# A change to a kernel

A Trainium2 kernel in raw Bass. Each change is traced through the code before it is run; then its result is given, and at the end why.

## The inputs

From the reference program:

~~~python
D_MODEL = 1024
BATCH = 1
SEQ = 512
DEPTH = 1
D_MIX = D_MODEL
D_LRU = D_MIX // 2
D_CONV = D_MIX - D_LRU
LRU_HEADS = 8
LRU_HEAD_DIM = D_LRU // LRU_HEADS
LRU_CONV_WIDTH = 4
LRU_C = 8.0
LRU_A_MIN = 0.9
LRU_A_MAX = 0.999
CONV_GROUPS = 8
CONV_GROUP_DIM = D_CONV // CONV_GROUPS
CONF_KERNEL = 31
PEER_HEADS = 8
PEER_N_KEYS = 128
PEER_N_EXPERTS = PEER_N_KEYS ** 2
PEER_D_QUERY = 256
PEER_HALF = PEER_D_QUERY // 2
PEER_TOPK = 16
PEER_BLOCK = 128
EPS = 1e-6
DEPTH_2 = 2
N_A_LAYERS = (DEPTH_2 + 1) // 2
N_B_LAYERS = DEPTH_2 - N_A_LAYERS
HEAD_DIM = 64
N_HEADS = D_MODEL // HEAD_DIM
N_KV = 4
GQA_R = N_HEADS // N_KV
KV_DIM = N_KV * HEAD_DIM
NUM_BUCKETS = 32
MAX_DISTANCE = 2048
CMP_BLOCK = 32
CMP_STRIDE = 16
CMP_HIDDEN = 256
SEL_BLOCK = 64
SEL_TOPN = 8
SEL_Q_CHUNK = 16
FORCE_BONUS = 100.0
WIN = 256
BAND_BLOCK = 128
DILATIONS = ((128, 1), (512, 4), (2048, 16))
N_DIL = len(DILATIONS)
FFN_HIDDEN = -(-8 * D_MODEL // (3 * 256)) * 256
RMS_EPS = 1e-6
def setup_inputs(seed=0):
    out = dict(first_inputs(seed))
    for name, value in second_inputs(seed + 1).items():
        if name != "x":
            out[name + "_2"] = value
    return out
def setup_inputs(seed=0):
    import zlib
    import numpy as np
    out = dict(_drawn_inputs(seed))
    spreads = {}
    factors = {'lru_b_rg': 6.112,
     'lru_b_ig': 5.395,
     'beta_lru': 2.999,
     'beta_conv': 2.772,
     'a_b_gate_2': 3.275,
     'a_pe_k_2': 8.0,
     'kv_norm_2': 4.103}
    for name, (base, spread) in spreads.items():
        noise = np.random.default_rng([zlib.crc32(name.encode()), seed]).standard_normal(out[name].shape)
        drawn = base * np.exp(spread * noise) if base else spread * noise
        out[name] = __import__('jax').numpy.asarray(drawn.astype(out[name].dtype))
    for name, factor in factors.items():
        out[name] = (out[name] * factor).astype(out[name].dtype)
    return out
~~~

## The kernel

This version passes the check below. Parts that the changes do not touch are left out, as marked.

~~~python
from contextlib import ExitStack
import numpy as np
import concourse.bass as bass
from concourse import mybir
P = 128
ALU = mybir.AluOpType
ACT = mybir.ActivationFunctionType
F32 = mybir.dt.float32
F32R = mybir.dt.float32r
I32 = mybir.dt.int32
U32 = mybir.dt.uint32
AX_X = mybir.AxisListType.X
T = 512
TT = T // P
D = 1024
DK = D // P
# ... lines 17 to 20 left out
PH, NKEY, TOPK = 8, 128, 16
SLOTS = PH * TOPK
HP = 2 * PH
NH, DH, NKV = 16, 64, 4
GR = NH // NKV
FK = 2816 // P
NBUCKET = 32
NCMP = (T - 32) // 16 + 1
CMP_POS = 32
# ... lines 30 to 46 left out
VEC = {}
_at = 0
for _name, _n in (("mix_g", DK), ("lru_w", LRU_TAPS * LK), ("lru_b", LK), ("b_rg", 2 * LK), ("b_ig", 2 * LK),
                  ("lam", 2 * LK), ("conf_w", CONF_TAPS * LK), ("conf_b", LK), ("conf_g", LK), ("conf_nb", LK),
                  ("beta_lru", LK), ("beta_conv", LK), ("ffn_g", DK), ("fin1_g", DK), ("a_mix_g", DK),
                  ("b_mix_g", DK), ("a_ffn_g", DK), ("b_ffn_g", DK), ("kv_g", DK), ("fin2_g", DK)):
    VEC[_name] = _at
# ... lines 54 to 60 stand in the diff
_u = _o = 0
for _name, _n, _k in STREAM:
    FIRST_UNIT[_name], FIRST_TILE[_name] = _u, _o
    _u += _n
    _o += _n // 2 if _k == 11 else _n
ARENA = 32000
# ... lines 67 to 80 stand in the diff
class Steps:
    def __init__(self, eng, sem):
        self.eng, self.sem, self.base, self.k = eng, sem, 0, 0
    def do(self, ins):
        ins.then_inc(self.sem, 1)
# ... lines 86 to 94 left out
        self.s, self.start, self.end, self.per = steps, start, end, per
    def __enter__(self):
        self.before = self.s.base, self.s.k
# ... lines 98 to 105 left out
def program(nc, t):
    with ExitStack() as ctx:
        def sb(name, shape, dtype=F32):
            return ctx.enter_context(nc.sbuf_tensor(name, shape, dtype))
        def sem(name):
            return ctx.enter_context(nc.semaphore(name))
        ps = ctx.enter_context(nc.psum_tensor("ps", [P, 8, 512], F32))
# ... lines 113 to 116 left out
        sq = sb("sq", [P, DK, T])
        rstd = sb("rstd", [P, T])
        std = sb("std", [P, T])
        ring = sb("ring", [P, RING, 11 * P])
        vec = sb("vec", [P, NVEC])
        consts = sb("consts", [P, NCONST])
        held = sb("held", [P, 7])
        in_gain, first_gain2 = sb("in_gain", [P, DK]), sb("first_gain2", [P, DK])
# ... lines 125 to 129 left out
        arena = sb("arena", [P, ARENA])
        rows_dram = nc.dram_tensor("bias_rows", (NH, ROWLEN), F32).ap()
        ident = consts[:, 0:P]
# ... lines 133 to 136 left out
        eps = consts[:, 4 * P + TOPK:4 * P + TOPK + 1]
        flip = consts[:, 4 * P + TOPK + 1:5 * P + TOPK + 1]
        center = consts[:, 5 * P + TOPK + 1:]
        class Region:
            def __init__(self, at=0):
                self.at = at
            def take(self, *shape):
                size = int(np.prod(shape))
                ap = arena[:, self.at:self.at + size]
                self.at += size
                assert self.at <= ARENA, self.at
                names = "abcd"[:len(shape)]
                if len(shape) > 1:
                    ap = ap.rearrange(f"p ({' '.join(names)}) -> p {' '.join(names)}",
                                      **dict(zip(names[:-1], shape[:-1])))
                return ap
# ... lines 153 to 160 left out
        def bank(b):
            return ps[:, b, :]
# ... lines 163 to 179 left out
        low = e.take(4, 2 * D)
        qT = low[:, 3, :].rearrange("p (a b) -> p a b", b=T)
        q_first = low[:, 3, :].rearrange("p (a b) -> p a b", b=P)
        skT = e.take(HP, NKEY)
# ... lines 184 to 204 left out
        proj = a.take(20, T)
        vtok = a.take(2, TT, 256)
        hg = a.take(2, 2, 2, 2 * NCMP)
# ... lines 208 to 233 stand in the diff
        n_hi, n_lo = rounded("n_hi", n_at, DK, T), rounded("n_lo", sq_at, DK, T)
        at = [arena_at + 4 * f.at + 4 * x for x in (0, FK * T)] + [arena_at + 4 * (ARENA - 11 * P * x) for x in (4, 2)]
# ... lines 236 to 255 left out
        w_landed = [sem(f"w_landed{j}") for j in range(RING)]
        unit_done = sem("unit_done")
        tile_drained = sem("tile_drained")
        split_hi, split_lo = sem("split_hi"), sem("split_lo")
        n_split_hi, n_split_lo = sem("n_split_hi"), sem("n_split_lo")
        square_ready, square_added, mean_done, root_done = (sem(x) for x in (
            "square_ready", "square_added", "mean_done", "root_done"))
# ... lines 263 to 269 stand in the diff
        sigb_ready, glu_ready, xc_ready = sem("sigb_ready"), sem("glu_ready"), sem("xc_ready")
        gates_ready, gates_read, a_ready, w_ready, root_ready = (sem(x) for x in (
# ... lines 272 to 284 left out
        def stream(pe, name, rhs):
            _, units, kt = next(s for s in STREAM if s[0] == name)
# ... lines 287 to 304 left out
        def split_rests(pool, name):
            _, units, kt = next(s for s in STREAM if s[0] == name)
            with pool.Fori(0, units // RING) as i:
                for j in range(RING):
                    pool.wait_ge(split_hi, split_units[name] + RING * i + j + 1)
                    pool.tensor_tensor(w_lo[:, j % 2, 0:kt * P], ring[:, j, 0:kt * P], w_hi[:, j % 2, 0:kt * P],
                                       ALU.subtract).then_inc(split_lo, 1)
        def act_stage(act, name, feed=(), first=None, drain=None, unroll=False):
            _, units, kt = next(s for s in STREAM if s[0] == name)
            u0, rounds = FIRST_UNIT[name], units // RING
            def hi(i, no):
                j = no % RING
                act.wait_ge(w_landed[j], 16 * (u0 // RING + 1 + i + no // RING))
                act.wait_ge(unit_done, u0 + RING * i + no - 1)
                act.copy(w_hi[:, j % 2, 0:kt * P], ring[:, j, 0:kt * P]).then_inc(split_hi, 1)
            def body(i, drain, last=False):
                for j in range(RING):
                    if not last or j + 2 < RING:
                        hi(i, j + 2)
                    if drain:
                        drain(i, j)
            for x in range(2):
                if feed:
                    feed[x]()
                hi(0, x)
            if feed:
                feed[2]()
            body(0, first)
            if unroll:
                for i in range(1, rounds - 1):
                    body(i, drain)
            else:
# ... lines 337 to 343 stand in the diff
        def split_high(act, name, k):
            act.activation(n_hi[:, k, :], hs[k], ACT.Copy, scale=GAIN[name][:, k:k + 1]).then_inc(n_split_hi, 1)
        def split_low(dve, name, k):
            dve.wait_ge(n_split_hi, split_tiles[name] + k + 1)
            dve.scalar_tensor_tensor(out=n_lo[:, k, :], in0=hs[k], scalar=GAIN[name][:, k:k + 1], in1=n_hi[:, k, :],
                                     op0=ALU.mult, op1=ALU.subtract).then_inc(n_split_lo, 1)
# ... lines 350 to 376 left out
        def split_unit(pe, name, i, j, hi, lo, first=None, read=None):
            _, units, kt = next(s for s in STREAM if s[0] == name)
            o0, c0, two = FIRST_TILE[name], split_units[name], kt == 11
            if two and j % 2 == 0:
                pe.wait_ge(tile_drained, o0 + 2 * i + j // 2 - 1)
            elif not two:
                wait_tile(pe, o0 + RING * i + j)
            pe.wait_ge(split_lo, c0 + RING * i + j + 1)
            passes = [(k, w, r) for k in range(kt) for w, r in ((w_hi, hi), (w_hi, lo), (w_lo, hi))]
            if first:
                passes = ([(k, w, hi) for k in range(kt) for w in (w_hi, w_lo)] + [(k, w_hi, lo) for k in range(kt)])
            for no, (k, w, r) in enumerate(passes):
                x, cols = k + kt * (j % 2) if two else k, slice(k * P, (k + 1) * P)
                if first and w is w_hi:
                    pe.wait_ge(n_split_hi if r is hi else n_split_lo, split_tiles[first] + k + 1)
                mm = pe.matmul(bank(j // 2 if two else j), w[:, j % 2, cols], r[:, x, :],
                               start=no == 0 and not (two and j % 2),
                               stop=no == len(passes) - 1 and not (two and not j % 2))
                if read and no % 3 == 2 and k < kt - 1:
                    mm.then_inc(read, 1)
            mm.then_inc(unit_done, 1)
        def stream_split(pe, name, hi, lo, start=0, end=None):
            _, units, kt = next(s for s in STREAM if s[0] == name)
            with pe.Fori(start, units // RING if end is None else end) as i:
                for j in range(RING):
                    split_unit(pe, name, i, j, hi, lo)
        def unit_full(eng, name, i, j):
            eng.wait_ge(unit_done, FIRST_UNIT[name] + RING * i + j + 1)
        def add_residual(dve, name, ks=range(DK)):
# ... lines 406 to 427 left out
        ex_ready, ex_done, ids_ready = (sem(x) for x in ("ex_ready", "ex_done", "ids_ready"))
        uv_landed = [sem(f"uv_landed{p}") for p in range(ALL_PAIRS)]
        dots_ready, gel_ready, diag_ready, uv_used = (sem(x) for x in ("dots_ready", "gel_ready", "diag_ready", "uv_used"))
        acc_ready = sem("acc_ready")
        acc_turned, peer_added = sem("acc_turned"), sem("peer_added")
# ... lines 433 to 440 stand in the diff
        REST_FROM, REST_TO = 5, 63
        QUERY_STEPS = HP * DK
        def query_steps(no):
            if not REST_FROM <= no < REST_TO:
# ... lines 445 to 450 stand in the diff
        ALL_SCORES = PH + 2 * PH
        def place_of(no):
# ... lines 453 to 464 stand in the diff
                if x == 0:
                    pe.wait_ge(tile_drained, QO - 1 if hd < 2 else QO + 2 * (hd - 1))
                pe.wait_ge(w_landed[u % RING], 16 * ((QU + u) // RING + 1))
                for k in range(DK):
                    if u == 0:
                        pe.wait_ge(ffn_ready, k + 1)
                    mm = pe.matmul(ps[:, 2 + hd % 2, P * x:P * x + P], ring[:, u % RING, k * P:(k + 1) * P], n[:, k, 0:P],
# ... lines 472 to 539 left out
            def turn_sum(tt):
                for q in range(2):
# ... lines 542 to 544 left out
                    for j in range(4):
                        tr = pe.transpose(ps[:, 5 + q, P * j:P * j + P], acc[q][:, P * j:P * j + P], ident)
                    tr.then_inc(acc_turned, 1)
            def bias_row(c):
                if c == 0:
                    pe.wait_ge(rel_in, 16)
                    pe.wait_ge(rel_neg, 1)
                pe.wait_ge(onehot_in, 16 * (c // 4 + 1))
# ... lines 553 to 560 stand in the diff
                    bias_row(BIAS_AT.index(no))
                if no < HP - 2 * HEADS_FIRST:
# ... lines 563 to 565 left out
                for step in query_steps(no):
                    rest_query(*divmod(step, DK))
# ... lines 568 to 578 stand in the diff
                act.wait_ge(peer_added, 2 * (TT - 1))
            if k >= 2:
                act.wait_ge(square_added, x - 3)
            dst = sums_a[:, 2 + which if k else which, 0:EARLY]
            if which:
                act.activation(dst, h[:, k, 0:EARLY], ACT.Square, scale=col("fin1_g", k)).then_inc(square_ready, 1)
# ... lines 585 to 595 left out
        def peer_act(act):
# ... lines 597 to 643 left out
            def gelu(no):
# ... lines 645 to 647 left out
                act.activation(gel[:, p, :], dots[:, p, :], ACT.Gelu_apprx_tanh,
                               scale=tok_scale[:, tt:tt + 1]).then_inc(gel_ready, 1)
            def keep_row(c):
                act.wait_ge(row_ready, c + 1)
# ... lines 652 to 658 stand in the diff
                    size = min(HALF_ROWS, ROWLEN - HALF_ROWS * x)
                    act.dma_start(rows_dram[:, HALF_ROWS * x:HALF_ROWS * x + size],
                                  rowbuf[0:NH, 0:size]).then_inc(rows_stored, 16)
            def keep_sum(tt):
                for q in range(2):
                    act.wait_ge(uv_used, TILE_GROUPS * (tt + 1))
# ... lines 665 to 670 stand in the diff
                if no in (4, 6):
                    keep_first_scores(HEADS_FIRST + no // 2 - 2)
# ... lines 673 to 677 left out
                    keep_rest_scores(REST_SCORES[no - 1])
                if hd + 2 < TT * ROUNDS and g == 4:
# ... lines 680 to 685 stand in the diff
                    keep_row(BIAS_AT.index(no - 1))
            keep_sum(TT - 1)
        def retrieve(dve, step, tt, i):
            dve.wait_ge(scores_drained, i + 1 if tt == 0 else PH + 2 * (i + 1))
# ... lines 690 to 770 left out
        def peer_dve(dve, step):
# ... lines 772 to 777 left out
            def add_sum(tt):
                for q in range(2):
                    dve.wait_ge(acc_turned, 2 * tt + q + 1)
                    part = h[:, 4 * q:4 * q + 4, P * tt:P * tt + P]
                    dve.tensor_tensor(part, ps[:, 5 + q, :].rearrange("p (a b) -> p a b", a=4), part,
                                      ALU.add).then_inc(peer_added, 1)
            for no in range(ALL_GROUPS):
                tt, hd, g = no // TILE_GROUPS, no // GROUPS, no % GROUPS
                dot_products(dve, no)
                if hd + 2 < TT * ROUNDS:
                    if g == 0:
                        parts = retrieve(dve, step, *divmod(hd + 2, ROUNDS))
                    next(parts)
# ... lines 791 to 797 stand in the diff
            early_add(dve, 2 * DK - 1)
            add_sum(TT - 1)
        def peer_pool(pool):
            pool.wait_ge(ylru_ready, LK)
            pool.dma_start(skT, t["sub_keys"]).then_inc(sk_in, 16)
            def gather(no):
# ... lines 804 to 809 left out
                if no % GROUPS == 0:
                    pool.wait_ge(ids_ready, no // GROUPS + 1)
                for r in range(PAIR):
                    pool.indirect_dma_start(uvrow[p][r], None, t["peer_uv"],
                                            bass.IndirectOffsetOnAxis(ap=expert_id[:, tt, slot + r:slot + r + 1], axis=0)
# ... lines 815 to 828 stand in the diff
            for j in range(RING):
                split_unit(pe, f"{l}_up", 0, j, n_hi, n_lo, first=None if j else f"{l}_ffn")
# ... lines 831 to 833 left out
            pe.wait_ge(tile_drained, FIRST_TILE[f"{l}_up"] + 2 * FK)
# ... lines 835 to 1136 left out
        def attn_tables(sp, L):
# ... lines 1138 to 1140 left out
            for it in range(8):
# ... lines 1142 to 1144 left out
                if L is LA:
                    sp.dma_start(tabA[:, x, :, 0:512], toeplitz(head, "sel", 512)).then_inc(L.tab_in[x], 16)
                    sp.dma_start(tabA[:, x, :, 512:896], toeplitz(head, "win", 384)).then_inc(L.tab_in[x], 16)
                else:
                    sp.dma_start(tabB0[x], toeplitz(head, "dil0", 256)).then_inc(L.tab_in[x], 16)
                    sp.dma_start(tabB[:, x, :, 0:512], toeplitz(head, "dil1", 512)).then_inc(L.tab_in[x], 16)
                    sp.dma_start(tabB[:, x, :, 512:1024], toeplitz(head, "dil2", 512)).then_inc(L.tab_in[x], 16)
        wg_in, w1_in, w2_in, pe_in, tcmp_in = (sem(x) for x in ("wg_in", "w1_in", "w2_in", "pe_in", "tcmp_in"))
        gl_ready, gl_biased, gate_ready, vt_turned, vt_copied, cin_ready, hc_ready, hg_ready, cmp_ready, cmp_copied = (
# ... lines 1154 to 1173 stand in the diff
            if scale is None:
                dve.tensor_tensor(to.rearrange("p o t -> p (o t)"), bank(j), rstd[:, :], ALU.mult).then_inc(tile_drained, 1)
            else:
                src, by = (x.rearrange("p (a t) -> p a t", a=TT)[:, :, ::-1] for x in (bank(j), rstd[:, :]))
                dve.scalar_tensor_tensor(out=to.rearrange("p o (a t) -> p (o a) t", a=TT), in0=src, scalar=scale, in1=by,
                                         op0=ALU.mult, op1=ALU.mult).then_inc(tile_drained, 1)
        def drain_units(dve, name, dst, start, end, scale=None):
# ... lines 1181 to 1216 stand in the diff
                for tile in range(2):
                    pe.matmul(ps[64 * half:64 * half + 64, 4, 0:62], w2[:, 0, tile, :], hg[:, 0, tile, half, :],
                              start=tile == 0, stop=tile == 1)
            for g in range(NKV):
                u, half = divmod(g, 2)
                for tile in range(2):
                    mm = pe.matmul(ps[0:NCMP, 5, 64 * g:64 * g + 64], hg[:, 1, tile, half, NCMP * u:NCMP * u + NCMP],
                                   w2[:, 1, tile, :], start=tile == 0, stop=tile == 1)
            mm.then_inc(cmp_ready, 1)
            pe.wait_ge(gate_ready, 1)
            pe.wait_ge(vt_copied, 4)
# ... lines 1228 to 1266 stand in the diff
            step.settle()
            step.do(dve.tensor_tensor(last, last, spread(first_gain2[:, :], P), ALU.mult))
            step.settle()
            dve.tensor_reduce(sums_a[:, 1, EARLY:T], last.rearrange("p k t -> p t k"), AX_X, ALU.add).then_inc(square_added, 1)
            first_rstd, ratio = sums_a[:, 2, :], sums_a[:, 3, :]
            dve.wait_ge(root_done, MEANS["a_mix"])
# ... lines 1273 to 1276 left out
            dve.wait_ge(mean_done, MEANS["a_mix"] + 1)
            dve.tensor_tensor(ratio, ratio, bank(5), ALU.mult).then_inc(ratio_ready, 1)
            dve.wait_ge(root_done, MEANS["a_mix"] + 1)
            step.do(dve.reciprocal(rstd[:, :], std[:, :]))
# ... lines 1281 to 1290 stand in the diff
                    for ab in range(2):
                        ins = dve.tensor_tensor(
                            cin[64 * ab:64 * ab + 64, kv, 2 * (g % 2) + g // 2, :].rearrange("p (b c) -> p b c", c=16),
# ... lines 1294 to 1325 stand in the diff
            for x in range(8):
# ... lines 1327 to 1333 stand in the diff
                split_unit(pe, "kv", 0, j, n_hi, n_lo, first=None if j else "kv")
                if j == 0:
# ... lines 1336 to 1341 left out
            pe.wait_ge(tile_drained, FIRST_TILE["kv"] + 12)
            turn_values(pe, kvB, (6, 8, 10), 3, vt_turned_b, vt_copied_b)
            stream_split(pe, "b_q", n_hi, n_lo, start=1)
            pe.wait_ge(tile_drained, FIRST_TILE["b_q"] + 24)
# ... lines 1346 to 1384 left out
            pool.wait_ge(tile_drained, FIRST_TILE["b_q"] + 24)
# ... lines 1386 to 1390 left out
        def _(sp):
            def load_x(k):
                sp.dma_start(h[:, 2 * k:2 * k + 2, :], t["x"][:, 2 * k:2 * k + 2, :]).then_inc(x_in[k], 16)
            for name, units, kt in STREAM:
                u0 = FIRST_UNIT[name]
                if name == "a_out":
                    layer_a_sp(sp)
# ... lines 1398 to 1404 stand in the diff
                            sp.wait_ge(row_ready, 4)
# ... lines 1406 to 1412 stand in the diff
                    sp.dma_start(ring[:, j, 0:kt * P],
                                 t[name][bass.ds(RING * i + j, 1)].rearrange("u p c -> p (u c)")).then_inc(w_landed[j], 16)
# ... lines 1415 to 1422 left out
                if name == "w_out":
                    for j in range(RING):
                        load(0, j, False)
                    for j in range(RING):
# ... lines 1427 to 1437 stand in the diff
                        load(i, j, False)
            for k in range(0, DK, 2):
                sp.wait_ge(n_ready, k + 1)
                sp.dma_start(t["out"][:, k:k + 1, :], n[:, k:k + 1, :]).then_inc(out_done, 16)
            sp.wait_ge(out_done, 16 * DK)
        @block.tensor
        def _(pe):
            def project(u):
# ... lines 1446 to 1448 left out
                for k in range(DK):
                    if u == 0:
                        pe.wait_ge(mix_ready, k + 1)
                    mm = pe.matmul(bank(u % RING), ring[:, u % RING, k * P:(k + 1) * P], ns[k], start=k == 0, stop=k == DK - 1)
# ... lines 1453 to 1500 left out
                    wait_tile(pe, FIRST_TILE["w_out"] + u)
# ... lines 1502 to 1824 left out
                dve.wait_ge(tile_drained, FIRST_TILE["w_out"] + k + 1)
# ... lines 1826 to 1879 left out
def units(w, order=None):
    w = np.asarray(w)
    k, o = w.shape[0] // P, w.shape[1] // P
    u = w.reshape(k, P, o, P).transpose(2, 1, 0, 3).reshape(o, P, k * P)
    return np.ascontiguousarray(u if order is None else u[list(order)])
def columns(v):
    return np.asarray(v).reshape(-1, P).T
def paired(w, axis):
    w = np.moveaxis(np.asarray(w), axis, 0)
    w = w.reshape(2, 2, GR, DH, *w.shape[1:])
    w = w.transpose(0, 2, 1, 3, *range(4, w.ndim)).reshape(NH * DH, *w.shape[4:])
    return np.moveaxis(w, 0, axis)
# ... lines 1892 to 1899 left out
        cols = at + np.arange(len(d))
# ... lines 1901 to 1921 left out
def layout(i):
    g = {k: np.asarray(v) for k, v in i.items()}
    vec = [g["mix_norm_g"][0], g["lru_conv_w"][0], g["lru_conv_b"][0], g["lru_b_rg"][0], g["lru_b_ig"][0],
           g["lru_lambda"][0], g["conf_conv_w"][0], g["conf_conv_b"][0], g["conf_norm_g"][0], g["conf_norm_b"][0],
           g["beta_lru"][0], g["beta_conv"][0], g["ffn_norm_g"][0], g["final_norm_g"], g["norm_mix_2"][0],
           g["norm_mix_2"][1], g["norm_ffn_2"][0], g["norm_ffn_2"][1], g["kv_norm_2"], g["final_norm_2"]]
    gw = np.stack([g["lru_w_rg"][0], g["lru_w_ig"][0]], 1).reshape(2, 2, LK, 2, 64, 64)
    gw = gw.transpose(3, 4, 0, 1, 2, 5).reshape(2, 64, 4 * LK, 64)
    a_in = g["a_w_in_2"][0]
# ... lines 1931 to 1941 left out
    return {
# ... lines 1943 to 1946 left out
        "w_in": units(g["w_in"][0], in_order),
        "w_out": out_halves(units(g["w_out"][0])),
# ... lines 1949 to 1955 stand in the diff
                                   .transpose(1, 3, 0, 2, 4).reshape(P, 2, CMP_POS // 2, 256)),
        "w2": np.ascontiguousarray(np.stack([g["a_w2_k_2"][0], g["a_w2_v_2"][0]]).reshape(2, 2, P, DH)
# ... lines 1958 to 1976 left out
~~~

## The check

Each version is built for the chip and then run in the instruction-level simulator with its race detector on. The run must end, and the outputs must be finite and agree with the reference within bounds. A version can fail by a data race, a semaphore race, a deadlock, NaN or inf, wrong values, a read of memory that it has not written, or a refusal by the build. The simulator fills memory that was never written with NaN and refuses most reads of bytes that still belong to an earlier tile. The race detector takes semaphore waits and drains, with what follows from them, as order. Queue order serves between TensorE's matmuls and transposes, except in the row-tile case below; on another engine it does not order a compute instruction's write after an earlier compute instruction's read, whatever the distance. It also counts as data races, when nothing orders them, two engines on one PSUM bank and 32-partition quadrant, reads included; two matmuls from different row tiles of one tiling mode into one bank and quadrant; and two Pool instructions in which different Q7 cores both read or both write the same 16 partitions, the cores being counted from each operand's start partition. A wait on an engine's compute instruction covers its earlier compute instructions. Most reads of SBUF or PSUM bytes last written under another tensor's name are refused, padding included.

## Change 1, to the kernel above

~~~diff
--- before.py
+++ after.py
@@ -54,7 +54,7 @@
     _at += _n
 NVEC = _at
 RING = 4
-STREAM = (("w_in", 16, DK), ("w_out", 8, DK), ("w_q", 32, DK), ("a_in", 20, DK), ("a_out", 8, DK),
+STREAM = (("w_in", 16, DK), ("w_out", 8, DK), ("w_q", 32, DK), ("a_in", 40, DK), ("a_out", 8, DK),
           ("a_up", 44, DK), ("a_down", 16, 11), ("kv", 12, DK), ("b_q", 24, DK), ("b_out", 8, DK),
           ("b_up", 44, DK), ("b_down", 16, 11))
 FIRST_UNIT, FIRST_TILE = {}, {}
@@ -67,14 +67,16 @@
 PAIR = 2
 GROUPS = TOPK // PAIR
 EARLY_PAIRS, ALL_PAIRS = 4, 7
-EARLY_GROUPS = 68
+EARLY_GROUPS, LATE_GROUPS = 68, 176
+IN_ORDER = (8, 9, 10, 11, 14, 15, 18, 19, 12, 13, 16, 17) + tuple(range(8))
+IN_UNITS = len(IN_ORDER)
 DIAGS = 4
 POOL_TAPS = (15, 15, 12, 4)
 PRODS = 4
 HALF_ROWS = 2048
 NROWCHUNK = -(-ROWLEN // 512)
 NCONST = 6 * P + TOPK + 1
-SPLIT = (("a_in", "a_mix"), ("a_up", "a_ffn"), ("a_down", None), ("kv", "kv"), ("b_q", "b_mix"),
+SPLIT = (("a_up", "a_ffn"), ("a_down", None), ("kv", "kv"), ("b_q", "b_mix"),
          ("b_up", "b_ffn"), ("b_down", None))
 def spread(ap, n):
     return ap.unsqueeze(len(ap.shape)).broadcast_to(list(ap.shape) + [n])
@@ -208,26 +210,31 @@
         kcmp = a.take(2, NCMP)
         vcmp = a.take(256)
         gateA = a.take(TT, 3 * NH)
-        w2 = a.take(2, 2, DH)
-        pe2 = a.take(2, CMP_POS)
-        wg = a.take(DK, 3 * NH)
         after = a.at
-        w1 = a.take(2, CMP_POS // 2, 256)
-        cin = a.take(2, NKV, NCMP * 16)
+        small = sq[:, 0:2, :].rearrange("p a b -> p (a b)")
+        wg = small[:, 0:3 * NH * DK].rearrange("p (a b) -> p a b", a=DK)
+        pe2 = small[:, 384:448].rearrange("p (a b) -> p a b", a=2)
+        w2 = small[:, 448:704].rearrange("p (a b c) -> p a b c", a=2, b=2)
+        relb = small[:, 704:704 + NH]
+        early = Region(20 * T)
+        in_early = [early.take(T - P) for _ in range(15)]
+        in_early += [Region(ARENA - (T - P)).take(T - P)] + [ring[:, j, D:D + T - P] for j in range(RING)]
+        assert e.at <= ARENA - (T - P)
+        wide = Region(early.at)
+        w1 = wide.take(2, CMP_POS // 2, 256)
+        cin = wide.take(2, NKV, NCMP * 16)
         a2 = Region(after)
         pA, ptA = a2.take(3, 2 * 928), a2.take(2, 16 * P)
         mxA, denA, invA = a2.take(3, 2, 3), a2.take(3, 2, 3), a2.take(3, 2, 3)
-        assert max(a.at, a2.at) <= ARENA - 4 * 11 * P
-        assert after <= 14000
-        relb = Region(14000).take(NH)
-        tail = Region(28 * T)
-        onehot, rowbuf = tail.take(HALF_ROWS), tail.take(HALF_ROWS)
-        tabA = Region(ARENA - 4 * 11 * P).take(2, 2, 896)
+        onehot, rowbuf = low[:, 3, :], skT.rearrange("p a b -> p (a b)")
+        tables = Region(ARENA - 4 * 896)
+        assert max(a2.at, wide.at) <= tables.at
+        tabA = tables.take(2, 2, 896)
         attn = sq
         f = Region()
         scaled, silu, gated = f.take(2, T), f.take(2, T), f.take(2, T)
         sums_f = arena[:, 0:3 * T].rearrange("p (a b) -> p a b", a=3)
-        sums_a = arena[:, 20 * T:24 * T].rearrange("p (a b) -> p a b", a=4)
+        sums_a = sq[:, 2:6, :]
         def rounded(name, at, *shape):
             assert at % 32 == 0
             return nc.alloc_sbuf_tensor_at(name, [P, *shape], F32R, offset=at)
@@ -263,7 +270,7 @@
         in_gain_ready, ratio_ready, turned_rstd, kv_read, wg_scaled = (sem(x) for x in (
             "in_gain_ready", "ratio_ready", "turned_rstd", "kv_read", "wg_scaled"))
         gated_ready, hid_hi_ready, hid_ready = sem("gated_ready"), sem("hid_hi_ready"), sem("hid_ready")
-        fin_ready, n_ready = sem("fin_ready"), sem("n_ready")
+        fin_ready, n_ready, in_ready = sem("fin_ready"), sem("n_ready"), sem("in_ready")
         dve_step, act_step = sem("dve_step"), sem("act_step")
         rel_neg, row_ready, row_copied, rows_stored = sem("rel_neg"), sem("row_ready"), sem("row_copied"), sem("rows_stored")
         gw_zero, gb_in = sem("gw_zero"), sem("gb_in")
@@ -337,7 +344,7 @@
                 with act.Fori(1, rounds - 1) as i:
                     body(i, drain)
             body(rounds - 1, drain, last=True)
-        GAIN = {"a_mix": in_gain, **{x: vec[:, VEC[x + "_g"]:VEC[x + "_g"] + DK] for x in ("a_ffn", "kv", "b_mix", "b_ffn")}}
+        GAIN = {x: vec[:, VEC[x + "_g"]:VEC[x + "_g"] + DK] for x in ("a_ffn", "kv", "b_mix", "b_ffn")}
         SQUARES = {"a_mix": 0, "a_ffn": 17, "kv": 25, "b_ffn": 33, "fin2": 41}
         ADDS = {"a_mix": 0, "a_ffn": 15, "kv": 22, "b_ffn": 29, "fin2": 36}
         MEANS = {"mix": 1, "conv": 2, "lru": 3, "tok": 4, "a_mix": 5, "a_ffn": 7, "kv": 8, "b_ffn": 9, "fin2": 10}
@@ -433,8 +440,14 @@
         ROUNDS = PH
         TILE_GROUPS = ROUNDS * GROUPS
         ALL_GROUPS = TT * TILE_GROUPS
-        LOOKUPS_DONE = ALL_GROUPS - 2 * GROUPS
-        BIAS_AT = [ALL_GROUPS - x for x in (13, 12, 11, 10, 7, 6, 5, 4)]
+        LAST_TILE = ALL_GROUPS - TILE_GROUPS
+        BIAS_AT = [LATE_GROUPS + x for x in (4, 5, 6, 7, 10, 11, 12, 13)]
+        GATE_AT = {LAST_TILE - 48 + x: (x // 2, x % 2) for x in range(4)}
+        GATE_AT.update({LAST_TILE + 8 + x: (2, x) for x in range(2)})
+        WG_AT = LAST_TILE - 96
+        RHS_AT = LAST_TILE + 8
+        IN_FROM, IN_TO = LAST_TILE + 10, ALL_GROUPS - 1
+        AU, AO = FIRST_UNIT["a_in"], FIRST_TILE["a_in"]
         QU, QO = FIRST_UNIT["w_q"], FIRST_TILE["w_q"]
         REST_U, REST_O = QU + HP, QO + HP
         HEADS_FIRST = 6
@@ -445,6 +458,12 @@
                 return range(0)
             per = REST_TO - REST_FROM
             return range(QUERY_STEPS * (no - REST_FROM) // per, QUERY_STEPS * (no - REST_FROM + 1) // per)
+        def in_steps(no):
+            if not IN_FROM <= no < IN_TO:
+                return range(0)
+            per = IN_TO - IN_FROM
+            return range(IN_UNITS * DK * (no - IN_FROM) // per, IN_UNITS * DK * (no - IN_FROM + 1) // per)
+        KEEP_IN = {no + 1: step // DK for no in range(ALL_GROUPS) for step in in_steps(no) if step % DK == DK - 1}
         query_group = {step: no for no in range(REST_TO) for step in query_steps(no)}
         KEEP_QUERY = {query_group[DK * u + DK - 1] + 1: u for u in range(HP)}
         REST_SCORES = {query_group[2 * DK * hd + 2 * DK - 1] + 2: hd for hd in range(PH)}
@@ -453,12 +472,20 @@
             tt, x = divmod(no, TILE_GROUPS)
             return tt, x * PAIR
         def pair_of(no):
-            return no % EARLY_PAIRS if no < EARLY_GROUPS else (no - EARLY_GROUPS + EARLY_PAIRS) % ALL_PAIRS
+            if EARLY_GROUPS <= no < LATE_GROUPS:
+                return (no - EARLY_GROUPS + EARLY_PAIRS) % ALL_PAIRS
+            return no % EARLY_PAIRS
         last_use, landings = {}, []
         for no in range(ALL_GROUPS):
             before = last_use.get(pair_of(no))
             last_use[pair_of(no)] = no
             landings.append((before, 1 if before is None else landings[before][1] + 1))
+        EARLY = P * (TT - 1)
+        def gate_logits(pe, tt, ks):
+            for k in ks:
+                mm = pe.matmul(ps[:, 7, 48 * tt:48 * tt + 48], h[:, k, P * tt:P * tt + P], wg[:, k, :],
+                               start=k == 0, stop=k == DK - 1)
+            return mm
         def peer_pe(pe):
             def first_query(u):
                 hd, x = divmod(u, 2)
@@ -553,8 +580,18 @@
                 if c >= 2:
                     pe.wait_ge(row_copied, c - 1)
                 w = min(512, ROWLEN - 512 * c)
-                pe.matmul(ps[0:NH, 4 + 3 * (c % 2), 0:w], relb[0:NBUCKET + 1, :],
+                pe.matmul(ps[0:NH, 4 + c % 2, 0:w], relb[0:NBUCKET + 1, :],
                           onehot[0:NBUCKET + 1, 512 * (c % 4):512 * (c % 4) + w], start=True, stop=True).then_inc(row_ready, 1)
+            def early_in(p, k):
+                if k == 0:
+                    pe.wait_ge(tile_drained, AO + p - 1)
+                    pe.wait_ge(w_landed[p % RING], 16 * ((AU + p) // RING + 1))
+                if p == 0:
+                    pe.wait_ge(in_ready, k + 1)
+                mm = pe.matmul(ps[:, p % 2, 0:EARLY], ring[:, p % RING, k * P:(k + 1) * P], n[:, k, 0:EARLY],
+                               start=k == 0, stop=k == DK - 1)
+                if k == DK - 1:
+                    mm.then_inc(unit_done, 1)
             for no in range(ALL_GROUPS):
                 weighted_rows(no)
                 if no in BIAS_AT:
@@ -568,11 +605,18 @@
                 if no in REST_SCORES:
                     rest_scores(REST_SCORES[no])
                 if no >= TILE_GROUPS and no % TILE_GROUPS == 5:
+                    if no > LAST_TILE:
+                        pe.wait_ge(row_copied, NROWCHUNK)
                     turn_sum(no // TILE_GROUPS - 1)
+                if no in GATE_AT:
+                    tt, part = GATE_AT[no]
+                    pe.wait_ge(wg_scaled, 1)
+                    pe.wait_ge(peer_added, 2 * (tt + 1))
+                    gate_logits(pe, tt, range(4 * part, 4 * part + 4))
+                for step in in_steps(no):
+                    early_in(*divmod(step, DK))
             turn_sum(TT - 1)
-            pe.wait_ge(row_copied, NROWCHUNK)
         SUMS_FROM = ALL_GROUPS - 2 * DK
-        EARLY = P * (TT - 1)
         def early_square(act, x):
             k, which = divmod(x, 2)
             if x == 0:
@@ -652,7 +696,7 @@
                 if c == 4:
                     act.wait_ge(rows_stored, 16)
                 w, x = min(512, ROWLEN - 512 * c), c // 4
-                act.mul(rowbuf[0:NH, 512 * (c % 4):512 * (c % 4) + w], ps[0:NH, 4 + 3 * (c % 2), 0:w],
+                act.mul(rowbuf[0:NH, 512 * (c % 4):512 * (c % 4) + w], ps[0:NH, 4 + c % 2, 0:w],
                         -1.0).then_inc(row_copied, 1)
                 if c in (3, NROWCHUNK - 1):
                     act.wait_ge(row_copied, c + 1)
@@ -665,6 +709,14 @@
                     if tt:
                         act.wait_ge(acc_turned, 2 * tt)
                     act.copy(acc[q], bank(2 * (tt % 2) + q)).then_inc(acc_ready, 1)
+            def early_rhs(k):
+                act.wait_ge(peer_added, 2 * (TT - 1))
+                act.wait_ge(uv_used, last_use[5] + 1)
+                act.activation(n[:, k, 0:EARLY], h[:, k, 0:EARLY], ACT.Copy,
+                               scale=in_gain[:, k:k + 1]).then_inc(in_ready, 1)
+            def keep_early_in(p):
+                act.wait_ge(unit_done, AU + p + 1)
+                act.copy(in_early[p], ps[:, p % 2, 0:EARLY]).then_inc(tile_drained, 1)
             for no in range(ALL_GROUPS):
                 gelu(no)
                 hd, g = divmod(no, GROUPS)
@@ -680,6 +732,11 @@
                     exps(hd + 2)
                 if no >= TILE_GROUPS and no % TILE_GROUPS == 3:
                     keep_sum(no // TILE_GROUPS - 1)
+                if RHS_AT <= no < RHS_AT + 4:
+                    for k in range(2 * (no - RHS_AT), 2 * (no - RHS_AT) + 2):
+                        early_rhs(k)
+                if no in KEEP_IN:
+                    keep_early_in(KEEP_IN[no])
                 if no >= SUMS_FROM:
                     early_square(act, no - SUMS_FROM)
                 if no - 1 in BIAS_AT:
@@ -791,7 +848,7 @@
                 weights(dve, no)
                 if tt and no % TILE_GROUPS == 7:
                     add_sum(tt - 1)
-                if no == LOOKUPS_DONE:
+                if no == LATE_GROUPS:
                     dve.memset(relb[NBUCKET:NBUCKET + 1, :], NEG).then_inc(rel_neg, 1)
                 if no > SUMS_FROM:
                     early_add(dve, no - 1 - SUMS_FROM)
@@ -815,14 +872,14 @@
                                             ).then_inc(uv_landed[p], 16)
             for no in range(ALL_GROUPS):
                 gather(no)
-                if no == ALL_GROUPS - TILE_GROUPS + GROUPS:
+                if no == WG_AT:
                     pool.dma_start(wg, t["a_gate"]).then_inc(wg_in, 16)
                     pool.dma_start(pe2, t["pe"]).then_inc(pe_in, 16)
                     pool.dma_start(w2, t["w2"]).then_inc(w2_in, 16)
-            pool.wait_ge(wg_in, 16)
-            pool.wait_ge(in_gain_ready, 1)
-            for k in range(DK):
-                pool.tensor_scalar(wg[:, k, :], wg[:, k, :], in_gain[:, k:k + 1], None, ALU.mult).then_inc(wg_scaled, 1)
+                if no == WG_AT + GROUPS:
+                    pool.wait_ge(wg_in, 16)
+                    pool.wait_ge(in_gain_ready, 1)
+                    pool.tensor_tensor(wg, wg, spread(in_gain[:, :], 3 * NH), ALU.mult).then_inc(wg_scaled, 1)
         silu_ready = {x: sem(f"silu_ready_{x}") for x in "ab"}
         def swiglu_pe(pe, l):
             x = "ab".index(l)
@@ -1154,20 +1211,20 @@
             sem(x) for x in ("gl_ready", "gl_biased", "gate_ready", "vt_turned", "vt_copied", "cin_ready", "hc_ready",
                              "hg_ready", "cmp_ready", "cmp_copied"))
         vt_turned_b, vt_copied_b, gate_flipped = sem("vt_turned_b"), sem("vt_copied_b"), sem("gate_flipped")
-        def turn_values(pe, src, first, groups, turned, copied):
+        def turn_values(pe, src, first, groups, turned, copied, banks=(6, 7)):
             for q in range(2 * groups):
                 x, tp = divmod(q, 2)
                 if q >= 2:
                     pe.wait_ge(copied, q - 1)
                 for j in range(4):
                     tt, gp = 2 * tp + j // 2, j % 2
-                    tr = pe.transpose(ps[:, 6 + q % 2, P * j:P * j + P], src[:, first[x] + gp, P * tt:P * tt + P], ident)
+                    tr = pe.transpose(ps[:, banks[q % 2], P * j:P * j + P], src[:, first[x] + gp, P * tt:P * tt + P], ident)
                 tr.then_inc(turned, 1)
-        def copy_values(dve, dst, groups, turned, copied):
+        def copy_values(dve, dst, groups, turned, copied, banks=(6, 7)):
             for q in range(2 * groups):
                 x, tp = divmod(q, 2)
                 dve.wait_ge(turned, q + 1)
-                dve.tensor_copy(dst[:, x, 2 * tp:2 * tp + 2, :], bank(6 + q % 2)).then_inc(copied, 1)
+                dve.tensor_copy(dst[:, x, 2 * tp:2 * tp + 2, :], bank(banks[q % 2])).then_inc(copied, 1)
         def drain_unit(dve, name, dst, i, j, scale=None):
             unit_full(dve, name, i, j)
             to = dst[:, bass.ds(RING * i + j, 1), :]
@@ -1181,36 +1238,43 @@
             with dve.Fori(start, end) as i:
                 for j in range(RING):
                     drain_unit(dve, name, dst, i, j, scale)
+        IN_BANKS = (0, 1, 2, 3, 6)
+        def last_columns(p):
+            return ps[:, IN_BANKS[p // 4], P * (p % 4):P * (p % 4) + P]
+        def hidden(kv, tile):
+            at = NKV * NCMP * (2 * kv + tile)
+            return ps[:, 0, at:at + NKV * NCMP]
         def layer_a_pe(pe):
-            for j in range(RING):
-                split_unit(pe, "a_in", 0, j, n_hi, n_lo, first=None if j else "a_mix")
-                if j == 0:
+            pe.wait_ge(peer_added, 2 * TT)
+            gate_logits(pe, TT - 1, range(DK)).then_inc(gl_ready, 1)
+            pe.wait_ge(in_ready, DK + 1)
+            pe.wait_ge(tile_drained, AO + IN_UNITS)
+            for p in range(IN_UNITS):
+                pe.wait_ge(w_landed[p % RING], 16 * ((AU + IN_UNITS + p) // RING + 1))
+                for k in range(DK):
+                    mm = pe.matmul(last_columns(p), ring[:, p % RING, k * P:(k + 1) * P], n[:, k, EARLY:T],
+                                   start=k == 0, stop=k == DK - 1)
+                mm.then_inc(unit_done, 1)
+                if p == 5:
                     pe.wait_ge(square_added, ADDS["a_ffn"])
                     for x in range(2):
                         pe.matmul(bank(4 + x), ones_d, sums_a[:, x, :], start=True, stop=True).then_inc(mean_done, 1)
-            pe.wait_ge(wg_scaled, DK)
-            for tt in range(TT):
-                for k in range(DK):
-                    mm = pe.matmul(ps[:, 6, 48 * tt:48 * tt + 48], h[:, k, P * tt:P * tt + P], wg[:, k, :],
-                                   start=k == 0, stop=k == DK - 1)
-            mm.then_inc(gl_ready, 1)
-            stream_split(pe, "a_in", n_hi, n_lo, start=1)
-            pe.wait_ge(tile_drained, FIRST_TILE["a_in"] + 1)
+            pe.wait_ge(tile_drained, AO + IN_UNITS + 1)
             for tt in range(TT):
                 tr = pe.transpose(ps[:, 5, P * tt:P * tt + P], rstd[:, P * tt:P * tt + P], ident)
             tr.then_inc(turned_rstd, 1)
-            pe.wait_ge(gl_biased, 1)
-            pe.wait_ge(tile_drained, FIRST_TILE["a_in"] + 20)
-            turn_values(pe, proj, (14, 18), 2, vt_turned, vt_copied)
             pe.wait_ge(w1_in, 16)
             for kv in range(2):
                 pe.wait_ge(cin_ready, kv + 1)
                 for tile in range(2):
                     for p in range(CMP_POS // 2):
-                        mm = pe.matmul(ps[:, 2 * kv + tile, 0:NKV * NCMP], w1[:, kv, p, P * tile:P * tile + P],
+                        mm = pe.matmul(hidden(kv, tile), w1[:, kv, p, P * tile:P * tile + P],
                                        cin[:, kv, :, p:p + 16 * (NCMP - 1) + 1:16], start=p == 0,
                                        stop=p == CMP_POS // 2 - 1)
                     mm.then_inc(hc_ready, 1)
+            pe.wait_ge(tile_drained, AO + IN_UNITS + 12)
+            turn_values(pe, proj, (14, 18), 2, vt_turned, vt_copied, (1, 2))
+            pe.wait_ge(gl_biased, 1)
             pe.wait_ge(w2_in, 16)
             pe.wait_ge(hg_ready, 4)
             for half in range(2):
@@ -1228,39 +1292,33 @@
             pe.matmul(ps[:, 7, 0:TT * 48], flip, gateA.rearrange("p a b -> p (a b)"), start=True,
                       stop=True).then_inc(gate_flipped, 1)
             pe.wait_ge(cmp_copied, 2)
+            pe.wait_ge(tile_drained, AO + 2 * IN_UNITS)
             attn_pe(pe, LA)
             pe.wait_ge(LA.o_drained, 8)
             stream(pe, "a_out", [attn[:, k, :] for k in range(DK)])
         def layer_a_act(act):
-            def first(ks):
-                for k in ks:
-                    act.wait_ge(peer_added, 2 * (TT - 1) + 1 + k // 4)
-                    split_high(act, "a_mix", k)
-            def last_squares():
-                act.wait_ge(square_added, 2 * DK - 2)
-                act.activation(sums_a[:, 2:4, :].rearrange("p a b -> p (a b)").rearrange("p (k t) -> p k t", k=DK),
-                               h[:, :, EARLY:T], ACT.Square).then_inc(square_ready, 1)
-                act.wait_ge(mean_done, MEANS["a_mix"])
-                act.activation(std[:, :], bank(4), ACT.Sqrt, bias=eps).then_inc(root_done, 1)
-            def second_root(i, j):
-                if j == 0:
-                    act.wait_ge(ratio_ready, 1)
-                    act.activation(std[:, :], sums_a[:, 3, :], ACT.Sqrt, bias=eps).then_inc(root_done, 1)
-            act_stage(act, "a_in", (lambda: first([0]), lambda: first(range(1, DK)), last_squares), second_root)
+            act.wait_ge(square_added, 2 * DK - 2)
+            act.wait_ge(peer_added, 2 * TT)
+            act.activation(sums_a[:, 2:4, :].rearrange("p a b -> p (a b)").rearrange("p (k t) -> p k t", k=DK),
+                           h[:, :, EARLY:T], ACT.Square).then_inc(square_ready, 1)
+            act.wait_ge(mean_done, MEANS["a_mix"])
+            act.activation(std[:, :], bank(4), ACT.Sqrt, bias=eps).then_inc(root_done, 1)
+            act.wait_ge(ratio_ready, 1)
+            act.activation(std[:, :], sums_a[:, 3, :], ACT.Sqrt, bias=eps).then_inc(root_done, 1)
             act.wait_ge(gl_biased, 1)
             act.activation(gateA, gateA, ACT.Sigmoid).then_inc(gate_ready, 1)
+            act.wait_ge(tile_drained, AO + IN_UNITS + 10)
             for kv in range(2):
                 for tile in range(2):
                     act.wait_ge(hc_ready, 2 * kv + tile + 1)
-                    act.activation(hg[:, kv, tile].rearrange("p a b -> p (a b)"), ps[:, 2 * kv + tile, 0:NKV * NCMP],
+                    act.activation(hg[:, kv, tile].rearrange("p a b -> p (a b)"), hidden(kv, tile),
                                    ACT.Gelu_apprx_tanh).then_inc(hg_ready, 1)
             act.wait_ge(cmp_ready, 1)
             act.copy(kcmp, ps[:, 4, 0:62]).then_inc(cmp_copied, 1)
             act.copy(vcmp[0:NCMP, :], ps[0:NCMP, 5, 0:256]).then_inc(cmp_copied, 1)
             attn_act(act, LA)
         def layer_a_dve(dve, step):
-            for k in range(DK):
-                split_low(dve, "a_mix", k)
+            dve.tensor_tensor(n[:, :, EARLY:T], h[:, :, EARLY:T], spread(in_gain[:, :], P), ALU.mult).then_inc(in_ready, 1)
             dve.wait_ge(square_ready, SQUARES["a_ffn"])
             last = sums_a[:, 2:4, :].rearrange("p a b -> p (a b)").rearrange("p (k t) -> p k t", k=DK)
             step.do(dve.tensor_reduce(sums_a[:, 0, EARLY:T], last.rearrange("p k t -> p t k"), AX_X, ALU.add))
@@ -1281,10 +1339,25 @@
             step.settle()
             step.do(dve.tensor_tensor(rstd[:, :], rstd[:, :], first_rstd, ALU.mult))
             step.settle()
-            drain_units(dve, "a_in", proj, 0, 2, -DH ** -0.5)
-            drain_units(dve, "a_in", proj, 2, 3)
+            dve.wait_ge(rows_stored, 32)
+            dve.wait_ge(tile_drained, AO + IN_UNITS)
+            def drain_in(p):
+                u = IN_ORDER[p]
+                for cols, src in ((slice(0, EARLY), in_early[p]), (slice(EARLY, T), last_columns(p))):
+                    to, by = proj[:, u, cols], rstd[:, cols]
+                    if src is not in_early[p]:
+                        dve.wait_ge(unit_done, AU + IN_UNITS + p + 1)
+                    if u < 8:
+                        to = to.rearrange("p (a t) -> p a t", t=P)
+                        src, by = (x.rearrange("p (a t) -> p a t", t=P)[:, :, ::-1] for x in (src, by))
+                        ins = dve.scalar_tensor_tensor(out=to, in0=src, scalar=-DH ** -0.5, in1=by, op0=ALU.mult, op1=ALU.mult)
+                    else:
+                        ins = dve.tensor_tensor(to, src, by, ALU.mult)
+                ins.then_inc(tile_drained, 1)
+            for p in range(4):
+                drain_in(p)
             dve.wait_ge(pe_in, 16)
-            dve.wait_ge(tile_drained, FIRST_TILE["a_in"] + 12)
+            dve.wait_ge(tile_drained, AO + IN_UNITS + 4)
             for kv in range(2):
                 for g in range(NKV):
                     rows = slice(64 * (g % 2), 64 * (g % 2) + 64)
@@ -1294,32 +1367,30 @@
                             proj[rows, 8 + 2 * kv + g // 2, 16 * ab:16 * ab + 16 * NCMP].rearrange("p (b c) -> p b c", c=16),
                             pe2[rows, kv, 16 * ab:16 * ab + 16].unsqueeze(1).broadcast_to([64, NCMP, 16]), ALU.add)
                 ins.then_inc(cin_ready, 1)
-            drain_units(dve, "a_in", proj, 3, 4)
+            for p in range(4, IN_UNITS):
+                drain_in(p)
             dve.wait_ge(gl_ready, 1)
             for k in range(DK):
                 step.do(dve.scalar_tensor_tensor(out=hs[k], in0=hs[k], scalar=col("fin1_g", k), in1=first_rstd,
                                                  op0=ALU.mult, op1=ALU.mult))
             step.settle()
-            drain_units(dve, "a_in", proj, 4, 5)
             dve.wait_ge(turned_rstd, 1)
             step.do(dve.tensor_copy(rstd_tok[:, :], ps[:, 5, 0:T:P]))
             step.settle()
             dve.wait_ge(gb_in, 16)
             for tt in range(TT):
-                ins = dve.scalar_tensor_tensor(out=gateA[:, tt, :], in0=ps[:, 6, 48 * tt:48 * tt + 48],
+                ins = dve.scalar_tensor_tensor(out=gateA[:, tt, :], in0=ps[:, 7, 48 * tt:48 * tt + 48],
                                                scalar=rstd_tok[:, tt:tt + 1], in1=gate_bias[:, :], op0=ALU.mult, op1=ALU.add)
             ins.then_inc(gl_biased, 1)
-            copy_values(dve, vtok, 2, vt_turned, vt_copied)
+            copy_values(dve, vtok, 2, vt_turned, vt_copied, (1, 2))
             dve.wait_ge(gate_flipped, 1)
             step.do(dve.tensor_copy(gateA.rearrange("p a b -> p (a b)"), ps[:, 7, 0:TT * 48]))
             step.settle()
             dve.wait_ge(tcmp_in, 128)
             attn_dve(dve, step, LA)
         def layer_a_pool(pool):
-            pool.wait_ge(peer_added, 2 * TT)
-            pool.wait_ge(rows_stored, 32)
+            pool.wait_ge(uv_used, ALL_GROUPS)
             pool.dma_start(w1, t["w1"]).then_inc(w1_in, 16)
-            split_rests(pool, "a_in")
             attn_pool(pool, LA)
         def layer_a_sp(sp):
             sp.wait_ge(rows_stored, 32)
@@ -1327,7 +1398,7 @@
                 src = bass.AP(tensor=rows_dram.tensor, offset=ROW_AT["cmp"] + x,
                               ap=[[CMP_LEN, 16], [ROWLEN, NH], [1, CMP_COLS]])
                 sp.dma_start(tcmp[16 * x:16 * x + 16, :, :], src).then_inc(tcmp_in, 16)
-            sp.wait_ge(unit_done, FIRST_UNIT["a_in"] + 20)
+            sp.wait_ge(tile_drained, AO + 2 * IN_UNITS)
             attn_tables(sp, LA)
         def layer_b_pe(pe):
             for j in range(RING):
@@ -1398,7 +1469,7 @@
                 if name == "b_out":
                     layer_b_sp(sp)
                 if name == "a_in":
-                    sp.wait_ge(ids_ready, TT * PH)
+                    sp.wait_ge(uv_used, last_use[4] + 1)
                     sp.dma_start(relb[0:NBUCKET, :], t["rel_bias_2"]).then_inc(rel_in, 16)
                     for x in range(2):
                         if x:
@@ -1406,7 +1477,7 @@
                         size = min(HALF_ROWS, ROWLEN - HALF_ROWS * x)
                         sp.dma_start(onehot[0:NBUCKET + 1, 0:size],
                                      t["onehot"][:, HALF_ROWS * x:HALF_ROWS * x + size]).then_inc(onehot_in, 16)
-                    sp.wait_ge(uv_used, ALL_GROUPS)
+                    sp.wait_ge(uv_used, last_use[6] + 1)
                 def load(i, j, first, past=0):
                     if not first:
                         sp.wait_ge(unit_done, u0 + past + RING * i + j - RING + 1)
@@ -1427,11 +1498,11 @@
                         sp.wait_ge(half_done, j + 1)
                         load(1, j, True)
                     continue
-                if name == "w_q":
+                if name in ("w_q", "a_in"):
                     for part in range(2):
-                        with sp.Fori(0, HP // RING) as i:
+                        with sp.Fori(0, units // 2 // RING) as i:
                             for j in range(RING):
-                                load(i, j, False, HP * part)
+                                load(i, j, False, units // 2 * part)
                     continue
                 with sp.Fori(1 if u0 == 0 else 0, units // RING) as i:
                     for j in range(RING):
@@ -1949,7 +2020,7 @@
         "w_q": units(g["peer_w_q"][0]),
         "sub_keys": np.ascontiguousarray(g["peer_sub_keys"][0].transpose(3, 0, 1, 2).reshape(P, HP, NKEY)),
         "peer_uv": np.ascontiguousarray(np.concatenate([g["peer_u"][0], g["peer_v"][0]], 1)),
-        "a_in": units(np.concatenate([paired(a_in[:, :D], 1), a_in[:, D:D + 1536]], 1)),
+        "a_in": units(np.concatenate([paired(a_in[:, :D], 1), a_in[:, D:D + 1536]], 1), IN_ORDER),
         "a_gate": np.ascontiguousarray(a_in[:, D + 1536:].reshape(DK, P, 3 * NH).transpose(1, 0, 2)),
         "pe": np.ascontiguousarray(np.stack([np.tile(g["a_pe_k_2"][0].T, (2, 1)), np.tile(g["a_pe_v_2"][0].T, (2, 1))], 1)),
         "w1": np.ascontiguousarray(np.stack([g["a_w1_k_2"][0], g["a_w1_v_2"][0]]).reshape(2, 2, CMP_POS // 2, DH, 256)
~~~

### Trace

1. The hunks in order.
- STREAM gives `a_in` 40 units; new constants IN_ORDER, LATE_GROUPS=176; `a_in` leaves SPLIT.
- The arena is laid out anew: wg, pe2, w2, relb in `sq[:,0:2]`, `in_early` at 10240, onehot/rowbuf over low[3]/skT, w1/cin at 16000, tabA at 28416, sums_a in `sq[:,2:6]`.
- Semaphore `in_ready` appears; GAIN loses `a_mix`.
- Schedules: BIAS_AT, GATE_AT, WG_AT, IN_FROM/TO, KEEP_IN, `pair_of`.
- PE peer loop: bias banks 4/5, `early_in` in banks 0/1, gate logits in bank 7.
- ACT: `early_rhs`, `keep_early_in`. DVE: memset of relb moved. Pool: wg load and scaling moved.
- Layer a: `last_columns` in banks 0,1,2,3,6, hidden in bank 0, values turned in banks 1/2, `drain_in` on DVE, shorter ACT and Pool parts.
- SP: earlier waits, two-part `a_in` load. Layout: `units(..., IN_ORDER)`.

2. Space. In floats, proj ends at 20*512=10240. The fifteen early slices of 384 end at 16000; the sixteenth starts at 31616. w1 is 2*16*256=8192, ending at 24192; cin is 2*4*31*16=3968, ending at 28160. tabA starts at 32000-3584=28416. The gap is 256 floats, 1024 bytes, so the assertion on `wide` holds. `small` reaches 720 of 1024. Ring slices D:D+384 end at 1408=11P, exactly the row.

3. Pairs. For no=173,174,175, (no-64)%7 gives 4,5,6, so these are the last uses of pairs 4 to 6. From 176 on only pairs 0 to 3 serve. SP waits for `last_use[4] + 1` before onehot and `last_use[6] + 1` before the ring load; ACT waits for `last_use[5] + 1` before n. Whether sq is free at WG_AT=96 rests on omitted lines, as does the place of acc against w1's earlier load.

4. Could the bias rows collide with the sum transposes? BIAS_AT is 180..183 and 186..189, alternating banks 4 and 5. `turn_sum(2)` at no=197 uses banks 5/6, and 197>192 takes `pe.wait_ge(row_copied, NROWCHUNK)`. Closed by that wait.

5. Does the early input loop hang? IN_FROM=202, IN_TO=255, 160 steps over 53 groups. At 202 the steps are 0..2, needing in_ready 3, which ACT supplies at 201. Unit 0 ends in group 204 and is kept at 205. Unit 1 ends at 207 and is kept at 208. Unit 2 starts in 207 and waits `AO + p - 1`=AO+1, supplied at 205. Unit 19 ends at 254 and is kept at 255. Each wait looks back, so no cycle appears. The banks 0/1 were copied by `keep_sum(2)` at 195; acc_turned, peer_added 6 and in_ready order that copy before unit 0.

6. Gate logits. Groups 144..147 and 200,201 cover tiles 0,1,2 in two halves, after peer_added 2, 4 and 6. DVE makes those at groups 71, 135 and 199. Tile 3 follows peer_added 8. No other printed matmul starts in bank 7 between the halves.

7. Old early slices are overwritten later by hg (12288 on), kcmp, vcmp and gateA (up to 13294). hg overlies slices 5 and 6, and ACT waits for `AO + IN_UNITS + 10`. gateA is written by DVE after `step.settle()`, which covers its reads of the slices. tabA waits for `AO + 2 * IN_UNITS`. These close.

8. The second pass on PE. `last_columns(p)` is `ps[:, IN_BANKS[p // 4], P * (p % 4):...]`, so p=0..3 share bank 0, p=4..7 bank 1, p=8..11 bank 2, p=12..15 bank 3, p=16..19 bank 6. Each unit writes all 128 partitions and ends in `mm.then_inc(unit_done, 1)`. Between units PE waits only for w_landed. DVE reads them in `drain_in` after `dve.wait_ge(unit_done, AU + IN_UNITS + p + 1)`. Can PE write one slice of a bank while DVE reads another?

9. Bank 0 first. The means are issued after unit p=5, and DVE computes rstd from `mean_done` 5 and 6. So when DVE drains p=0..3, PE is past p=5, and all four writes of bank 0 are done. That bank closes.

10. Bank 1. After p=0..3 DVE waits for pe_in and for its own tile_drained AO+24, makes cin, and calls `drain_in(4)`. That waits for unit_done AU+25. The mean wait had established AU+26. The writes of p=6 and p=7 raise it to AU+27 and AU+28, and no DVE wait up to this read asks for either. PE has no wait on tile_drained between p=6 and p=19. So DVE's read of bank 1, columns 0..127, is unordered with PE's writes of columns 256..511, on the same four quadrants.

11. Does another chain close it? pe_in comes from Pool at group 96. rows_stored and tile_drained AO+20 come from before the second pass. ratio_ready, root_done and square_added lead back at most to the mean matmuls. turned_rstd, behind the entire second pass, is waited for only after all the drains. Nothing orders PE's p=6. The Trainium skill's PSUM page says that TensorE writing and VectorE reading the same bank and quadrant collide even at disjoint columns, and asks for semaphores by bank.

12. A later trip is the same: p=8 reads bank 2 after AU+29, while p=9..11 write it up to AU+32; p=16 reads bank 6 after AU+37 while p=17..19 write it. PE may happen to run ahead during the long rstd and cin work, yet that is timing, not order.

13. Later bank uses. Hidden results in bank 0 follow cin_ready, which follows the drains of p=0..3. Values in banks 1/2 wait for AO+32, twelve drains, so p=4..11 are read. These close.

14. Weighing. The per-unit wait on banks shared by four units is printed in full and has no closing line. The places of acc and of sq's older contents stay unseen. No hang, size or value fault appears before it. The forecast is a PSUM bank conflict between PE's second `a_in` pass and DVE's `drain_in`, first at p=4 against p=6 and 7.

Verdict before the run: it fails with a data race (chance of passing: 17 in 100).

### Result

The version failed with a data race.

~~~text
RaceCondition: Single-core race (core 0)
READ(h) without proper synchronization with prior op WRITE(h) which is DVE instruction #3057, but this READ is only synchronized with DVE instructions through #3054.
Prior Instruction I-14988 : DVE TensorTensor wait:S[acc_turned]>=7 out=[dt.float32@h_set+384:[[4096, 128], [512, 4], [1, 128]]] in=[dt.float32@ps_set+2560:[[4096, 128], [1, 512]], dt.float32@h_set+384:[[4096, 128], [512, 4], [1, 128]]] op=AluOpType.add  update:S[peer_added]++1
Current Instruction I-14991 : DVE TensorTensor out=[dt.float32@n_set+384:[[4096, 128], [512, 8], [1, 128]]] in=[dt.float32@h_set+384:[[4096, 128], [512, 8], [1, 128]], dt.float32@in_gain_set:[[8, 128], [1, 8], [0, 128]]] op=AluOpType.mult  update:S[in_ready]++1
~~~

## Trying a fix

The message is not step 10's fault. Prior write I-14988, DVE #3057, is `add_sum(TT - 1)` with q=0 (`acc_turned` 7 = 2*3+0+1), which adds into h columns 384..511. Current read I-14991 is the new first line of `layer_a_dve`, multiplying those columns by `in_gain`; it is synchronized only through #3054. The replaced `split_low` waited for `n_split_hi`, which ACT raised after `peer_added`; the new line has no wait. It needs `peer_added` at 2*TT, covering both halves, placed before the read. Missing order also shows twice later. As steps 8 to 12 found, `drain_in` reads a bank whose remaining slices PE still writes. Likewise ACT reads one `hidden` slice of bank 0 after its own `hc_ready` while PE writes the next. Both need whole-bank waits.

~~~diff
--- before.py
+++ after.py
@@ -1311,5 +1311,5 @@
             for kv in range(2):
                 for tile in range(2):
-                    act.wait_ge(hc_ready, 2 * kv + tile + 1)
+                    act.wait_ge(hc_ready, 4)
                     act.activation(hg[:, kv, tile].rearrange("p a b -> p (a b)"), hidden(kv, tile),
                                    ACT.Gelu_apprx_tanh).then_inc(hg_ready, 1)
@@ -1319,4 +1319,5 @@
             attn_act(act, LA)
         def layer_a_dve(dve, step):
+            dve.wait_ge(peer_added, 2 * TT)
             dve.tensor_tensor(n[:, :, EARLY:T], h[:, :, EARLY:T], spread(in_gain[:, :], P), ALU.mult).then_inc(in_ready, 1)
             dve.wait_ge(square_ready, SQUARES["a_ffn"])
@@ -1347,5 +1348,5 @@
                     to, by = proj[:, u, cols], rstd[:, cols]
                     if src is not in_early[p]:
-                        dve.wait_ge(unit_done, AU + IN_UNITS + p + 1)
+                        dve.wait_ge(unit_done, AU + IN_UNITS + 4 * (p // 4) + 4)
                     if u < 8:
                         to = to.rearrange("p (a t) -> p a t", t=P)
~~~

DVE's own eighth `peer_added` precedes the new wait, so it cannot hang. PE's second pass needs no `tile_drained` between its units, so waiting for AU+24, 28, 32, 36 and 40 adds no cycle. The four `hidden` groups need only `w1_in` and both `cin_ready` counts, neither of which waits for ACT's gelu. The remaining risk is a further fault behind these: the left-out place of `acc` against the earlier w1 load, or attention's reuse of `sq`. Chance of passing: 72 in 100.

The patched version passed the check.

The run confirms that DVE's read of h is now ordered after its own adds; the patched version was not run on a chip. The `peer_added` wait cures the reported fault. The two bank waits answer conflicts visible in the code, but no run tested either alone. They give up overlap: draining a slice while PE fills the rest of its bank, and ACT's gelu during the later hidden matmuls.

## Why change 1 failed

The deciding rule is the check's own: only semaphore waits and drains, with what follows from them, order two DVE instructions, and queue order serves only TensorE. The Trainium skill's VectorE page agrees in part: the pipeline flush after every DVE op, which it calls DRAIN and which is not a drain that the check counts, does not make a same-engine read after write safe. The old order ran from DVE through ACT and back; the change gave PE and ACT `peer_added, 2 * TT`, but not DVE.

Whether this pair harms a chip is unclear. The page's measured stale data are a statistic used at once and a tail read directly after its write; here one more add likely follows the named one, and the page lists one intervening DVE op among the things that removed the stale reads. That second add's half, k=4 to 7, is read without a wait too, but the reader starts at k=0 and reaches it later.

The trace in hindsight. Right outcome by a wrong cause. The trace never tested DVE's opening read of h; steps 8 to 12 decided for banks. Step 14's "first at p=4 against p=6 and 7" is false: the run stopped earlier, at I-14991.

The bank conflict of steps 8 to 12 stands in the code, though no run shows it; the patched version removes it with `4 * (p // 4) + 4`.

Step 13's "These close" is false for `hidden`: ACT reads tile 0 in bank 0 after `hc_ready` 1 while PE may write tile 1 there. No run shows this either; the patched version waits for `hc_ready` 4, since all four slices share the bank.

Step 8's "Between units PE waits only for w_landed" overlooks `pe.wait_ge(square_added, ADDS["a_ffn"])` after p=5; that wait does not order p=6 or p=7 against DVE's reads of bank 1.

Step 3 left acc and sq to omitted lines.

To carry over. When a change removes or replaces an instruction that waited on a semaphore, check that what now touches the same bytes is still ordered, by a wait, a drain or what follows from them, after the earlier conflicting accesses. Those of its own engine count too, except on TensorE, where queue order serves unless different row tiles of one tiling mode write into one bank and quadrant. The removed wait may have carried that order through another engine.
